# Start-up scheduling: priorities of the small parameter loads and issue order of the first RMS norm's sums of squares

A Trainium2 kernel in Tile, reviewed for correctness before it was run.

## The reference

~~~python
import math
import jax, jax.numpy as jnp
from jax import lax
import numpy as np
D_MODEL = 2048
BATCH = 1
SEQ = 512
DEPTH = 1
D_MIX = D_MODEL
C_CONV = D_MIX // 2
CONV_GROUP_DIM = 128
N_CONV_GROUPS = C_CONV // CONV_GROUP_DIM
CONV_WIDTH = 31
D_DN = D_MIX - C_CONV
DN_HEAD_DIM = 128
N_DN_HEADS = D_DN // DN_HEAD_DIM
SHORT_CONV_WIDTH = 4
CHUNK = 64
D_FF = 4 * D_MODEL
EPS = 1e-6
OFF_CONF = 0
OFF_QKV = OFF_CONF + 2 * C_CONV
OFF_Z = OFF_QKV + 3 * D_DN
OFF_B = OFF_Z + D_DN
OFF_A = OFF_B + N_DN_HEADS
D_IN = OFF_A + N_DN_HEADS
kernel_name = "hybrid_conformer_gated_deltanet_block"
def rms_norm(x, w):
    xf = x.astype(jnp.float32)
    y = xf * lax.rsqrt(jnp.mean(xf * xf, axis=-1, keepdims=True) + EPS)
    return (y * w.astype(jnp.float32)).astype(x.dtype)
def causal_depthwise_conv(x, w):
    k_width, ch = w.shape
    return lax.conv_general_dilated(
        x, w[:, None, :].astype(x.dtype), window_strides=(1,),
        padding=[(k_width - 1, 0)], dimension_numbers=("NWC", "WIO", "NWC"),
        feature_group_count=ch)
def l2_normalize(x):
    return x * lax.rsqrt(jnp.sum(x * x, axis=-1, keepdims=True) + EPS)
def conformer_conv_group(p, b_glu, dw_w, dw_b, ln_g, ln_b):
    bsz, seq, _ = p.shape
    p = p + b_glu.astype(p.dtype)
    h = p[..., :C_CONV] * jax.nn.sigmoid(p[..., C_CONV:])
    h = causal_depthwise_conv(h, dw_w) + dw_b.astype(h.dtype)
    hg = h.astype(jnp.float32).reshape(bsz, seq, N_CONV_GROUPS, CONV_GROUP_DIM)
    mu = jnp.mean(hg, axis=-1, keepdims=True)
    var = jnp.mean(jnp.square(hg - mu), axis=-1, keepdims=True)
    hn = ((hg - mu) * lax.rsqrt(var + EPS)).reshape(bsz, seq, C_CONV)
    hn = hn * ln_g.astype(jnp.float32) + ln_b.astype(jnp.float32)
    return jax.nn.silu(hn).astype(p.dtype)
def chunked_gated_delta_rule(q, k, v, g, beta):
    bsz, seq, nh, dk = q.shape
    dv = v.shape[-1]
    nc = seq // CHUNK
    q = q * (dk ** -0.5)
    def to_chunks(t):
        return t.reshape(bsz, nc, CHUNK, nh, -1).transpose(0, 3, 1, 2, 4)
    q, k, v = to_chunks(q), to_chunks(k), to_chunks(v)
    g = g.reshape(bsz, nc, CHUNK, nh).transpose(0, 3, 1, 2)
    beta = beta.reshape(bsz, nc, CHUNK, nh).transpose(0, 3, 1, 2)
    g = jnp.cumsum(g, axis=-1)
    causal = jnp.tril(jnp.ones((CHUNK, CHUNK), dtype=bool))
    strict = jnp.tril(jnp.ones((CHUNK, CHUNK), dtype=bool), -1)
    decay = jnp.exp(jnp.where(causal, g[..., :, None] - g[..., None, :], -jnp.inf))
    k_beta = k * beta[..., None]
    v_beta = v * beta[..., None]
    a = jnp.where(strict, jnp.einsum("bhncd,bhnsd->bhncs", k_beta, k) * decay, 0.0)
    eye = jnp.eye(CHUNK, dtype=jnp.float32)
    t_mat = lax.linalg.triangular_solve(eye + a, jnp.broadcast_to(eye, a.shape),
                                        left_side=True, lower=True, unit_diagonal=True)
    u = jnp.einsum("bhncs,bhnsd->bhncd", t_mat, v_beta)
    w = jnp.einsum("bhncs,bhnsd->bhncd", t_mat, k_beta * jnp.exp(g)[..., None])
    q_g = q * jnp.exp(g)[..., None]
    k_g = k * jnp.exp(g[..., -1:] - g)[..., None]
    last_decay = jnp.exp(g[..., -1])
    intra = jnp.einsum("bhncd,bhnsd->bhncs", q, k) * decay
    def step(state, inp):
        w_i, u_i, qg_i, kg_i, ld_i = inp
        v_new = u_i - jnp.einsum("bhcd,bhde->bhce", w_i, state)
        o_inter = jnp.einsum("bhcd,bhde->bhce", qg_i, state)
        state = state * ld_i[..., None, None] + jnp.einsum("bhcd,bhce->bhde", kg_i, v_new)
        return state, (v_new, o_inter)
    xs = tuple(jnp.moveaxis(t, 2, 0) for t in (w, u, q_g, k_g, last_decay))
    s0 = jnp.zeros((bsz, nh, dk, dv), jnp.float32)
    _, (v_new, o_inter) = lax.scan(step, s0, xs)
    v_new = jnp.moveaxis(v_new, 0, 2)
    o_inter = jnp.moveaxis(o_inter, 0, 2)
    o = o_inter + jnp.einsum("bhncs,bhnse->bhnce", intra, v_new)
    return o.transpose(0, 2, 3, 1, 4).reshape(bsz, seq, nh, dv)
def gated_deltanet_group(p, conv_w, a_log, dt_bias, norm_w):
    bsz, seq, _ = p.shape
    dtype = p.dtype
    qkv = jax.nn.silu(causal_depthwise_conv(p[..., :3 * D_DN], conv_w))
    qkv = qkv.astype(jnp.float32).reshape(bsz, seq, 3, N_DN_HEADS, DN_HEAD_DIM)
    q = l2_normalize(qkv[:, :, 0])
    k = l2_normalize(qkv[:, :, 1])
    v = qkv[:, :, 2]
    z = p[..., 3 * D_DN:4 * D_DN].astype(jnp.float32).reshape(bsz, seq, N_DN_HEADS, DN_HEAD_DIM)
    b_raw = p[..., 4 * D_DN:4 * D_DN + N_DN_HEADS].astype(jnp.float32)
    a_raw = p[..., 4 * D_DN + N_DN_HEADS:4 * D_DN + 2 * N_DN_HEADS].astype(jnp.float32)
    beta = jax.nn.sigmoid(b_raw)
    g = -jnp.exp(a_log.astype(jnp.float32)) * jax.nn.softplus(a_raw + dt_bias.astype(jnp.float32))
    o = chunked_gated_delta_rule(q, k, v, g, beta)
    o = o * lax.rsqrt(jnp.mean(o * o, axis=-1, keepdims=True) + EPS) * norm_w.astype(jnp.float32)
    o = o * jax.nn.silu(z)
    return o.reshape(bsz, seq, D_DN).astype(dtype)
def setup_inputs(seed: int = 0) -> dict:
    key = jax.random.key(seed)
    ks = jax.random.split(key, 20)
    f32 = jnp.float32
    x = jax.random.normal(ks[0], (BATCH, SEQ, D_MODEL), f32)
    norm1_w = 1.0 + 0.02 * jax.random.normal(ks[1], (DEPTH, D_MODEL), f32)
    w_in = jax.random.normal(ks[2], (DEPTH, D_MODEL, D_IN), f32) * D_MODEL ** -0.5
    b_glu = 0.02 * jax.random.normal(ks[3], (DEPTH, 2 * C_CONV), f32)
    conf_dw_w = jax.random.normal(ks[4], (DEPTH, CONV_WIDTH, C_CONV), f32) * CONV_WIDTH ** -0.5
    conf_dw_b = 0.02 * jax.random.normal(ks[5], (DEPTH, C_CONV), f32)
    conf_ln_g = 1.0 + 0.02 * jax.random.normal(ks[6], (DEPTH, C_CONV), f32)
    conf_ln_b = 0.02 * jax.random.normal(ks[7], (DEPTH, C_CONV), f32)
    dn_conv_w = jax.random.normal(ks[8], (DEPTH, SHORT_CONV_WIDTH, 3 * D_DN), f32) * SHORT_CONV_WIDTH ** -0.5
    dn_a_log = jnp.log(jax.random.uniform(ks[9], (DEPTH, N_DN_HEADS), f32, 1.0, 16.0))
    dt = jnp.exp(jax.random.uniform(ks[10], (DEPTH, N_DN_HEADS), f32, math.log(1e-3), math.log(1e-1)))
    dn_dt_bias = dt + jnp.log(-jnp.expm1(-dt))
    dn_norm_w = 1.0 + 0.02 * jax.random.normal(ks[11], (DEPTH, DN_HEAD_DIM), f32)
    w_out = jax.random.normal(ks[12], (DEPTH, D_MIX, D_MODEL), f32) * D_MIX ** -0.5
    norm2_w = 1.0 + 0.02 * jax.random.normal(ks[13], (DEPTH, D_MODEL), f32)
    w_mlp_up = jax.random.normal(ks[14], (DEPTH, D_MODEL, D_FF), f32) * D_MODEL ** -0.5
    w_mlp_down = jax.random.normal(ks[15], (DEPTH, D_FF, D_MODEL), f32) * D_FF ** -0.5
    final_norm_w = 1.0 + 0.02 * jax.random.normal(ks[16], (D_MODEL,), f32)
    return {"x": x, "norm1_w": norm1_w, "w_in": w_in, "b_glu": b_glu,
            "conf_dw_w": conf_dw_w, "conf_dw_b": conf_dw_b, "conf_ln_g": conf_ln_g,
            "conf_ln_b": conf_ln_b, "dn_conv_w": dn_conv_w, "dn_a_log": dn_a_log,
            "dn_dt_bias": dn_dt_bias, "dn_norm_w": dn_norm_w, "w_out": w_out,
            "norm2_w": norm2_w, "w_mlp_up": w_mlp_up, "w_mlp_down": w_mlp_down,
            "final_norm_w": final_norm_w}
def reference(x, norm1_w, w_in, b_glu, conf_dw_w, conf_dw_b, conf_ln_g, conf_ln_b,
              dn_conv_w, dn_a_log, dn_dt_bias, dn_norm_w, w_out, norm2_w,
              w_mlp_up, w_mlp_down, final_norm_w):
    h = x
    for l in range(DEPTH):
        u = rms_norm(h, norm1_w[l])
        proj = u @ w_in[l]
        conv_out = conformer_conv_group(proj[..., OFF_CONF:OFF_QKV], b_glu[l], conf_dw_w[l],
                                        conf_dw_b[l], conf_ln_g[l], conf_ln_b[l])
        dn_out = gated_deltanet_group(proj[..., OFF_QKV:], dn_conv_w[l], dn_a_log[l],
                                      dn_dt_bias[l], dn_norm_w[l])
        mix = jnp.concatenate([conv_out, dn_out], axis=-1)
        h = h + mix @ w_out[l]
        m = rms_norm(h, norm2_w[l]) @ w_mlp_up[l]
        h = h + jnp.square(jax.nn.relu(m)) @ w_mlp_down[l]
    return rms_norm(h, final_norm_w)
_drawn_inputs = setup_inputs
def setup_inputs(seed=0):
    import zlib
    import numpy as np
    out = dict(_drawn_inputs(seed))
    spreads = {}
    factors = {'norm1_w': 3.456,
     'b_glu': 29.733,
     'conf_dw_b': 20.111,
     'conf_ln_g': 45.816,
     'conf_ln_b': 56.384,
     'dn_norm_w': 6.957,
     'norm2_w': 10.61,
     'final_norm_w': 8.407}
    for name, (base, spread) in spreads.items():
        noise = np.random.default_rng([zlib.crc32(name.encode()), seed]).standard_normal(out[name].shape)
        drawn = base * np.exp(spread * noise) if base else spread * noise
        out[name] = __import__('jax').numpy.asarray(drawn.astype(out[name].dtype))
    for name, factor in factors.items():
        out[name] = (out[name] * factor).astype(out[name].dtype)
    return out
~~~

## The kernel before

This version passed the check below.

Parts that the change does not touch are left out, as marked.

~~~python
from contextlib import ExitStack
import concourse.bass as bass
import concourse.tile as tile
from concourse import mybir
from concourse.masks import make_identity
from concourse._compat import with_exitstack
F32 = mybir.dt.float32
F32R = mybir.dt.float32r
AF = mybir.ActivationFunctionType
ALU = mybir.AluOpType
AX = mybir.AxisListType
P = 128
SEQ = 512
NT = SEQ // P
D = 2048
KT = D // P
NG = 8
NH = 8
WCONV = 31
WSHORT = 4
DFF = 4 * D
FB = 512
NROWS = 22
HB = 4
ORDER = "A0 K0 K1 K2 K3 I0 K4 K5 Z0 C0 H0 C1 H1 C2 H2 C3 K6 K7 I1 H3 C4 H4 C5 H5 C6 H6 C7 H7"
EPS = 1e-6
DRAW = 5
NPK, TAPS, Y_PTK, Y_PX2 = 2, 3, 5, 1
S1, S2, S3 = 1, 1, 1
Y_CPT, Y_CPB, Y_PX, Y_XX, Y_POT, Y_PTQ = 14, 8, 2, 3, 4, 10
C_CONF = 0
C_GATE = 1024
C_Q = 2048
C_K = 3072
C_V = 4096
C_Z = 5120
C_AB = 6144
@with_exitstack
def tile_hybrid_block(ctx: ExitStack, tc: tile.TileContext, x, norm1_w, w_in, b_glu, dw_w, dw_b,
                      ln_g, ln_b, dn_conv_w, a_log, dt_bias, dn_norm_w, w_out, norm2_w, w_up,
                      w_down, final_w, out):
    nc = tc.nc
    PSUM = bass.MemoryType.PSUM
    x, out = x[0], out[0]
    w_in, w_out, w_up, w_down = w_in[0], w_out[0], w_up[0], w_down[0]
    const = ctx.enter_context(tc.tile_pool(name="const", bufs=1))
    const.tile([P, 8], F32, name="const_filler")
    act_pool = ctx.enter_context(tc.tile_pool(name="actp", bufs=2 * KT))
    w_pool = ctx.enter_context(tc.tile_pool(name="wp", bufs=4))
    dram = ctx.enter_context(tc.tile_pool(name="scratch", bufs=2, space=bass.MemoryType.DRAM))
    ps_mm = ctx.enter_context(tc.tile_pool(name="ps_mm", bufs=4, space=PSUM))
    aux_banks = ExitStack()
    ps_aux = aux_banks.enter_context(tc.tile_pool(name="ps_aux", bufs=4, space=PSUM))
    small = ctx.enter_context(tc.tile_pool(name="small", bufs=4))
    small.tile([P, 48], F32, tag="small_filler", bufs=1, name="small_filler")
    mixers = ExitStack()
    row_pool = mixers.enter_context(tc.tile_pool(name="rowp", bufs=1))
    mixc = mixers.enter_context(tc.tile_pool(name="mixc", bufs=1))
    inv_pool = mixers.enter_context(tc.tile_pool(name="inv", bufs=1))
    tmp = mixers.enter_context(tc.tile_pool(name="tmp", bufs=1))
    def tt(tag, name, shape=(P, NT, P), dtype=F32, bufs=1):
        return tmp.tile(list(shape), dtype, tag=tag, name=name, bufs=bufs)
    def bank(name):
        return ps_aux.tile([P, NT, P], F32, tag="aux", name=name)
    def bc(ap):
        return ap.unsqueeze(2).to_broadcast([P, NT, P])
    free_rows = list(range(NROWS))
    row_of = {}
    def row(name, shape=(P, SEQ)):
        i = free_rows.pop(0)
        row_of[name] = i
        return row_pool.tile(list(shape), F32, tag=f"row{i}", name=name)
    def release(name):
        free_rows.append(row_of.pop(name))
    xp = [[None] * 4 for _ in range(NT)]
    for t in range(NT):
        with tc.high_priority(offset=(1000000, 995000, 975000, 970000)[t]):
            for c in range(4):
                xp[t][c] = row(f"x{t}{c}")
                nc.sync.dma_start(xp[t][c], x[t * P:(t + 1) * P, c * 512:(c + 1) * 512])
    ident = const.tile([P, P], F32, name="ident")
    make_identity(nc, ident)
    ones = const.tile([P, P], F32, name="ones")
    nc.gpsimd.memset(ones, 1.0)
    upper = mixc.tile([P, P], F32, name="upper")
    nc.gpsimd.affine_select(out=upper, in_=ones, compare_op=ALU.is_ge, fill=0.0, base=0,
                            pattern=[[1, P]], channel_multiplier=-1)
    strict = tt("v", "strict", (P, NT, P))[:, 0]
    nc.gpsimd.affine_select(out=strict, in_=ones, compare_op=ALU.is_gt, fill=0.0, base=0,
                            pattern=[[-1, P]], channel_multiplier=1)
    strict_r = mixc.tile([P, P], F32R, name="strict_r")
    nc.gpsimd.tensor_copy(strict_r, strict)
    neg_half = const.tile([P, NT], F32, name="neg_half")
    nc.gpsimd.memset(neg_half, -0.5)
    half = const.tile([P, NT], F32, name="half")
    nc.gpsimd.memset(half, 0.5)
    NV = 2 * KT + 3 * NG + 1
    norm1_c = const.tile([P, KT], F32, name="norm1_c")
    vec_cols = const.tile([P, NV], F32, name="vec_cols")
    sc_cols = mixc.tile([P, WSHORT, 3 * NH], F32, name="sc_cols")
    dw_cols = mixc.tile([P, WCONV, NG], F32, name="dw_cols")
    n1_rows = tt("xx", "n1_rows", (P, NT, P))[:KT, 0]
    with tc.high_priority(offset=990000):
        nc.sync.dma_start(n1_rows, norm1_w[0].rearrange("(r c) -> r c", c=P))
    vec_rows = tt("kg", "vec_rows", (P, NT, P))[:NV, 0]
    r = 0
    for v in (norm2_w, b_glu, dw_b, ln_g, ln_b, dn_norm_w):
        n = v.shape[1] // P
        nc.sync.dma_start(vec_rows[r:r + n, :], v[0].rearrange("(r c) -> r c", c=P))
        r += n
    sc_rows = tt("kd", "sc_rows", (P, NT, P))[:WSHORT * 3 * NH, 0]
    nc.sync.dma_start(sc_rows, dn_conv_w[0].rearrange("t (g c) -> (t g) c", c=P))
    nr = WCONV * NG // 2
    dw_rows = tt("vr", "dw_rows", (P, NT, P))[:nr, 0:2]
    nc.sync.dma_start(dw_rows, dw_w[0].rearrange("t (g c) -> (t g) c", c=P)
                      .rearrange("(two r) c -> r two c", two=2))
    block_mask = const.tile([P, 4], F32, name="block_mask")
    nc.gpsimd.memset(block_mask, 1.0)
    nc.gpsimd.affine_select(out=block_mask, in_=block_mask, compare_op=ALU.is_ge, fill=0.0, base=0,
                            pattern=[[-32, 4]], channel_multiplier=1)
    nc.gpsimd.affine_select(out=block_mask, in_=block_mask, compare_op=ALU.is_ge, fill=0.0, base=31,
                            pattern=[[32, 4]], channel_multiplier=-1)
    def load_pair(src, shape, name, sub=nc.vector, first=False):
        with tc.high_priority(offset=980000 if first else 2500):
            raw = w_pool.tile(shape, F32, tag="wraw", bufs=3, name=f"wraw_{name}")
            nc.sync.dma_start(raw, src)
        with tc.high_priority(offset=942000 if first else 2500):
            hi = w_pool.tile(shape, F32R, tag="whi", name=f"whi_{name}")
            lo = w_pool.tile(shape, F32R, tag="wlo", name=f"wlo_{name}")
            nc.scalar.copy(hi, raw)
            sub.tensor_sub(lo, raw, hi.bitcast(F32))
        return hi, lo
    def mm3(ps, sta, mov, start, stop, more=False):
        nc.tensor.matmul(ps, lhsT=sta[0], rhs=mov[0], start=start, stop=False, skip_group_check=more)
        nc.tensor.matmul(ps, lhsT=sta[0], rhs=mov[1], start=False, stop=False, skip_group_check=more)
        nc.tensor.matmul(ps, lhsT=sta[1], rhs=mov[0], start=False, stop=stop, skip_group_check=more)
    def act_pair(name):
        return (act_pool.tile([P, SEQ], F32R, tag="act", name=f"{name}_h"),
                act_pool.tile([P, SEQ], F32R, tag="act", name=f"{name}_l"))
    def rstd_rows(pool, ss, scale, name):
        s = pool.tile([P, 1], F32, tag="rs_s", name=f"rs_s{name}")
        nc.vector.reduce_sum(s, ss, axis=AX.X)
        nc.vector.tensor_scalar(s, s, scale, EPS, ALU.mult, ALU.add)
        rr = pool.tile([P, 1], F32, tag="rs_r", name=f"rs_r{name}")
        nc.gpsimd.tensor_tensor(rr, s, neg_half[:, 0:1], ALU.pow)
        return rr
    uT = []
    def square_sum(src, dst, name, eng, tag="c0"):
        junk = tt(tag, name, (P, SEQ))
        if eng is nc.scalar:
            nc.scalar.activation(junk, src, AF.Square, accum_out=dst)
        else:
            nc.vector.scalar_tensor_tensor(junk, src, 1.0, src, ALU.mult, ALU.mult, accum_out=dst)
    for t in range(NT):
        with tc.high_priority(offset=(960000, 955000, 930000, 920000)[t]):
            ss = small.tile([P, 4], F32, tag="ss", name=f"ss{t}")
            for c in range(4):
                square_sum(xp[t][c], ss[:, c:c + 1], f"j{t}{c}", (nc.scalar, nc.vector)[c % 2], ("c0", "c1")[c % 2])
            rr = rstd_rows(small, ss, 1.0 / D, f"x{t}")
            for c in range(4):
                if c == 3:
                    nc.scalar.activation(xp[t][c], xp[t][c], AF.Copy, scale=rr)
                else:
                    (nc.gpsimd if t > 1 and c == 2 else nc.vector).tensor_scalar(xp[t][c], xp[t][c], rr, None, ALU.mult)
    def split_bank(pt, wcol, pair, toks=slice(0, SEQ)):
        hi, lo = pair[0][:, toks], pair[1][:, toks]
        flat = pt.rearrange("p n c -> p (n c)")
        nc.scalar.activation(hi, flat, AF.Copy, scale=wcol)
        nc.vector.scalar_tensor_tensor(lo, flat, wcol, hi.bitcast(F32), ALU.mult, ALU.subtract)
        return pair
    def transposes(pieces, ks, pts, place=lambda ins: ins):
        for t in range(NT):
            for pt, k in zip(pts, ks):
                place(nc.tensor.transpose(pt[:, t], pieces(k, t), ident))
    def x_columns(k, t):
        return xp[t][k // 4][:, k % 4 * P:(k % 4 + 1) * P]
    def transpose_half(i, groups):
        toks = slice(256 * i, 256 * i + 256)
        for pairs in groups:
            pts = [pool.tile([P, 2, 2, P], F32, tag=tag, name=f"pt_u{i}_{p}") for p, pool, tag in pairs]
            for t in range(2):
                for (p, _, _), pt in zip(pairs, pts):
                    for e in range(2):
                        nc.tensor.transpose(pt[:, e, t], x_columns(2 * p + e, 2 * i + t), ident)
            with tc.high_priority(offset=(940000, 910000)[i]):
                for (p, _, _), pt in zip(pairs, pts):
                    for e in range(2):
                        k = 2 * p + e
                        split_bank(pt[:, e], norm1_c[:, k:k + 1], uT[k], toks)
    with tc.high_priority(offset=953000):
        pn = ps_aux.tile([P, 512], F32, tag="aux", name="pn")
# ... lines 192 to 200 left out
    pv = ps_aux.tile([P, 512], F32, tag="aux", name="pv")
    nc.tensor.transpose(pv[:, :NV], vec_rows, ident[:NV, :NV])
    nc.vector.tensor_copy(vec_cols, pv[:, :NV])
    pvs, pvd = pv[:, 96:192], pv[:, 192:192 + 2 * nr]
    nc.tensor.transpose(pvs, sc_rows, ident[:96, :96])
    nc.vector.tensor_scalar(sc_cols.rearrange("p t g -> p (t g)"), pvs, 0.5, None, ALU.mult)
    for i in range(2):
        nc.tensor.transpose(pvd[:, i * nr:(i + 1) * nr], dw_rows[:, i], ident[:nr, :nr])
    nc.vector.tensor_scalar(dw_cols.rearrange("p t g -> p (t g)"), pvd, 0.5, None, ALU.mult)
    norm2_c = vec_cols[:, :KT]
    bglu_c = vec_cols[:, KT:2 * KT]
    dwb_c = vec_cols[:, 2 * KT:2 * KT + NG]
    half_cols = const.tile([P, 3 * NG + 1], F32, name="half_cols")
    nc.vector.tensor_scalar(half_cols[:, 0:NG], bglu_c[:, NG:], 0.5, None, ALU.mult)
    nc.vector.tensor_scalar(half_cols[:, NG:3 * NG + 1], vec_cols[:, 2 * KT + NG:], 0.5, None, ALU.mult)
    hgate_c = half_cols[:, 0:NG]
    hlng_c = half_cols[:, NG:2 * NG]
    hlnb_c = half_cols[:, 2 * NG:3 * NG]
    hdn_c = half_cols[:, 3 * NG:3 * NG + 1]
    pending = []
    pin = tc.keep_in_program_order
    def drain(kind):
        for p in list(pending):
            if p[2].startswith(kind):
                pending.remove(p)
                for _ in p[0]:
                    pass
    def start(kind, gen):
        drain(kind)
        pending.append([gen, next(gen), kind])
    def advance():
        for p in list(pending):
            p[1] -= 1
            if p[1] <= 0:
                p[1] = next(p[0], None)
                if p[1] is None:
# ... lines 237 to 240 left out
    def in_weights(col, j, name, sub=nc.vector, first=False):
        return load_pair(w_in[j * 1024:(j + 1) * 1024, col:col + P]
                         .rearrange("(k p) c -> p k c", p=P), [P, 8, P], f"{name}{j}", sub, first)
    def in_tile(col, name, sub=nc.vector):
        ps = ps_mm.tile([P, SEQ], F32, tag="mm", name=f"pin_{name}")
        for j in range(2):
            w = in_weights(col, j, name, sub)
            for k in range(8):
                mm3(ps, (w[0][:, k], w[1][:, k]), uT[8 * j + k],
                    start=(j == 0 and k == 0), stop=(j == 1 and k == 7))
                if k % 2:
                    advance()
        return ps
    def fl(t):
        return t.rearrange("p n c -> p (n c)")
    ab_raw = mixc.tile([P, KT, 16], F32, tag="ab_raw", bufs=1, name="ab_raw")
    with tc.high_priority(offset=990000):
        nc.sync.dma_start(ab_raw, w_in[:, C_AB:C_AB + 16].rearrange("(k p) c -> p k c", p=P))
    ab_w = mixc.tile([P, KT, 2, 16], F32R, tag="ab_w", bufs=1, name="ab_w")
    nc.scalar.copy(ab_w[:, :, 0], ab_raw)
    nc.vector.tensor_sub(ab_w[:, :, 1], ab_raw, ab_w[:, :, 0].bitcast(F32))
    alog = small.tile([P, NH], F32, tag="alog", bufs=1, name="alog")
    nc.sync.dma_start(alog, a_log.to_broadcast([P, NH]))
    dtb = small.tile([P, NH], F32, tag="dtb", bufs=1, name="dtb")
    nc.sync.dma_start(dtb, dt_bias.to_broadcast([P, NH]))
    def decay_products(pabT, toks):
        for k in range(KT):
            nc.tensor.matmul(pabT[:32, toks], lhsT=ab_w[:, k].rearrange("p a b -> p (a b)"),
                             rhs=uT[k][0][:, toks], start=(k == 0), stop=False)
            nc.tensor.matmul(pabT[:16, toks], lhsT=ab_w[:, k, 0], rhs=uT[k][1][:, toks],
                             start=False, stop=(k == KT - 1))
    def decay_columns(pabT):
        abT = tt("c2", "abT", (P, SEQ))
        nc.scalar.copy(abT[:32], pabT[:32])
        pab = ps_aux.tile([P, NT, 2, 16], F32, tag="aux", name="pab")
# ... lines 276 to 278 left out
        ab = mixc.tile([P, NT, 16], F32, tag="ab", bufs=1, name="ab")
        nc.vector.tensor_copy(ab, pab[:, :, 0])
        nc.vector.tensor_add(ab, pab[:, :, 1], ab)
        def st(name, shape=(P, NT, NH)):
            return mixc.tile(list(shape), F32, tag=name, bufs=1, name=name)
# ... lines 284 to 298 left out
        poly = st("poly")
        nc.vector.tensor_scalar(poly, s2, 2.0 / 19, 2.0 / 17, ALU.mult, ALU.add)
        for m in (15, 13, 11, 9, 7, 5, 3, 1):
            nc.vector.tensor_mul(poly, poly, s2)
# ... lines 303 to 308 left out
        nc.vector.scalar_tensor_tensor(glog, za, -1.0, ea.unsqueeze(1).to_broadcast([P, NT, NH]),
                                       ALU.mult, ALU.mult)
        gh = mixc.tile([P, 2, NT, NH], F32R, tag="gh", bufs=1, name="gh")
        nc.scalar.copy(gh[:, 0], glog)
        nc.vector.tensor_sub(gh[:, 1], glog, gh[:, 0].bitcast(F32))
        pg = ps_aux.tile([P, 3, NT, NH], F32, tag="aux", name="pg")
# ... lines 315 to 317 left out
        nc.scalar.activation(eg, pg, AF.Exp)
        return beta, gh.bitcast(F32), eg
    def conv_group(g, pa, pgt):
        th = tt("c0", f"cth{g}")
        nc.scalar.activation(fl(th), pgt, AF.Tanh, bias=hgate_c[:, g:g + 1], scale=0.5)
        av = tt("c1", f"cav{g}")
        nc.scalar.activation(fl(av), pa, AF.Identity, bias=bglu_c[:, g:g + 1])
        hh = tt("c2", f"chh{g}", (P, SEQ))
        nc.vector.scalar_tensor_tensor(hh, fl(th), 1.0, fl(av), ALU.add, ALU.mult)
        acc = tt("c3", f"cacc{g}", (P, SEQ))
        nc.scalar.activation(acc, hh, AF.Identity, scale=dw_cols[:, WCONV - 1, g:g + 1],
                             bias=dwb_c[:, g:g + 1])
        for j in range(1, WCONV):
            nc.vector.scalar_tensor_tensor(acc[:, j:], hh[:, :SEQ - j],
                                           dw_cols[:, WCONV - 1 - j, g:g + 1], acc[:, j:],
                                           ALU.mult, ALU.add)
            if j % TAPS == 0:
                yield 2
        yield Y_CPT
        pt = bank(f"cpt{g}")
        for t in range(NT):
            pin(nc.tensor.transpose(pt[:, t], acc[:, t * P:(t + 1) * P], ident))
        stats = small.tile([P, NT, nc.vector.BN_STATS_DIM], F32, tag="bst", bufs=2, name=f"bst{g}")
        mv = small.tile([P, NT, 2], F32, tag="mv", bufs=2, name=f"mv{g}")
# ... lines 342 to 344 left out
        vs = small.tile([P, NT], F32, tag="vs", bufs=2, name=f"vs{g}")
        nc.vector.tensor_scalar(vs, mv[:, :, 1], EPS, None, ALU.add)
        rs = small.tile([P, NT], F32, tag="crs", bufs=2, name=f"crs{g}")
        with ahead():
            nc.gpsimd.tensor_tensor(rs, vs, neg_half[:, 0:NT], ALU.pow)
        hn = tt("c4", f"chn{g}")
        for t in range(NT):
            nc.vector.tensor_scalar(hn[:, t], pt[:, t], mv[:, t, 0:1], rs[:, t:t + 1],
                                    ALU.subtract, ALU.mult)
        yield Y_CPB
        pb = bank(f"cpb{g}")
        for t in range(NT):
            pin(nc.tensor.transpose(pb[:, t], hn[:, t], ident))
        xh = tt("c1", f"cxh{g}")
        nc.scalar.activation(xh, pb, AF.Identity, scale=hlng_c[:, g:g + 1],
                             bias=hlnb_c[:, g:g + 1])
        th2 = tt("c0", f"cth2{g}")
        nc.scalar.activation(th2, xh, AF.Tanh)
        mixes[g] = row(f"mix{g}")
        nc.vector.scalar_tensor_tensor(mixes[g], fl(th2), 1.0, fl(xh), ALU.add, ALU.mult)
    def short_conv(ps, which, h, tag, acc):
        af = fl(acc)
        gi = which * NH + h
        nc.scalar.activation(af, ps, AF.Copy, scale=sc_cols[:, WSHORT - 1, gi:gi + 1])
        for j in range(1, WSHORT):
            nc.vector.scalar_tensor_tensor(af[:, j:], ps[:, :SEQ - j],
                                           sc_cols[:, WSHORT - 1 - j, gi:gi + 1], af[:, j:],
                                           ALU.mult, ALU.add)
        th = tt("d0", f"{tag}th{h}")
        nc.scalar.activation(th, acc, AF.Tanh)
        nc.vector.scalar_tensor_tensor(acc, th, 1.0, acc, ALU.add, ALU.mult)
        return acc
    def ahead():
        return tc.high_priority(offset=600)
    def square_sums(ps, ss, h, name):
        for t in range(NT):
            junk = tt("sj", f"{name}j{h}{t}", (P, P))
            nc.scalar.activation(junk, ps[:, t], AF.Square, accum_out=ss[:, t:t + 1])
    def head_keys(h, pk):
        pd = bank(f"pd{h}")
        def decay_sums(i):
            ug = tt("ug", f"ug{h}{i}", dtype=F32R)
            with ahead():
                (nc.gpsimd, nc.vector)[i].tensor_mul(ug, upper.unsqueeze(1).to_broadcast([P, NT, P]),
                                                     bc(glog_split[:, i, :, h]))
            return ug
        def add_sums(i, ug):
            pin(nc.tensor.matmul(fl(pd), lhsT=strict_r, rhs=fl(ug), start=(i == 0), stop=(i == 1)))
        add_sums(0, decay_sums(0))
        k = row(f"k{h}", (P, NT, P))
# ... lines 395 to 400 left out
        nc.scalar.activation(dec, pd, AF.Exp)
        with ahead():
            nc.gpsimd.tensor_mul(dec, dec, upper.unsqueeze(1).to_broadcast([P, NT, P]))
        yield Y_PTK
        ptk = bank(f"ptk{h}")
        for t in range(NT):
            pin(nc.tensor.transpose(ptk[:, t], k[:, t], ident))
        kss = small.tile([P, NT], F32, tag="kss", bufs=HB + 2, name=f"kss{h}")
        square_sums(ptk, kss, h, "k")
        nc.vector.tensor_scalar(kss, kss, EPS, None, ALU.add)
        br = small.tile([P, 2, NT], F32, tag="br", bufs=HB + 2, name=f"br{h}")
        nc.vector.reciprocal(br[:, 0], kss)
        nc.vector.tensor_mul(br[:, 0], br[:, 0], beta[:, :, h])
        nc.vector.tensor_scalar(br[:, 1], br[:, 0], -1.0, None, ALU.mult)
        pkk = bank(f"pkk{h}")
        for t in range(NT):
            pin(nc.tensor.matmul(pkk[:, t], lhsT=k[:, t], rhs=k[:, t], start=True, stop=True))
        na = row(f"na{h}", (P, NT, P))
        for t in range(NT):
            nc.vector.scalar_tensor_tensor(na[:, t], pkk[:, t], br[:, 1, t:t + 1], dec[:, t],
                                           ALU.mult, ALU.mult)
        kn = small.tile([P, NT], F32, tag="kn", bufs=HB + 2, name=f"kn{h}")
        with ahead():
            nc.gpsimd.tensor_tensor(kn, kss, half, ALU.pow)
        keys[h] = (k, dec, na, kn, br)
    def invert_blocks(bt, keys):
        n = HB * NT * 4
        size, step = P * NT * P, 32 * NT * P + 32
        src = dram.tile([HB, 4 * step], F32, tag="blk_in", name=f"blk_in{bt}")
        dst = blocks[bt] = dram.tile([HB * 4, 32, NT, 32], F32, tag="blk_out", name=f"blk_out{bt}")
        a = inv_pool.tile([n, 32, 32], F32, tag="inv_a", name=f"inv_a{bt}")
        for i, key in enumerate(keys):
            nc.gpsimd.dma_start(src[i, :size].rearrange("(s t c) -> s t c", t=NT, c=P), key[2])
        diag = (src.rearrange("h (b r) -> (h b) r", r=step)[:, :step - 32]
                .rearrange("q (s t c) -> q t s c", t=NT, c=P)[:, :, :, :32])
        for t in range(NT):
            nc.gpsimd.dma_start(a[t * 4 * HB:(t + 1) * 4 * HB], diag[:, t])
        g = inv_pool.tile([n, 32, 32], F32, tag="inv_g", name=f"inv_g{bt}")
# ... lines 439 to 441 left out
        for j in range(31):
            w = 31 - j
            tm = inv_pool.tile([n, 256], F32, tag="inv_t", bufs=1, name=f"inv_t{bt}_{j}")
            tv = tm[:, :(j + 1) * w].rearrange("n (m i) -> n m i", i=w)
            pin(nc.gpsimd.tensor_mul(tv, a[:, j:j + 1, j + 1:].to_broadcast([n, j + 1, w]),
                                     g[:, :j + 1, j:j + 1].to_broadcast([n, j + 1, w])))
            pin(nc.gpsimd.tensor_add(g[:, :j + 1, j + 1:], g[:, :j + 1, j + 1:], tv))
            yield 2 if 6 <= j < 25 else 1
        for t in range(NT):
            nc.gpsimd.dma_start(dst[:, :, t], g[t * 4 * HB:(t + 1) * 4 * HB])
    def read_blocks(h):
        y = tt("y", f"y{h}")
# ... lines 454 to 457 left out
        b0 = h % HB * 4
        with ahead():
            nc.gpsimd.memset(xx, 0.0)
            read = nc.gpsimd.dma_start(yc, blocks[h // HB][b0:b0 + 4].rearrange("b s t c -> (b s) t c"))
            if h != HB - 1:
                pin(read)
            nc.gpsimd.tensor_mul(y.rearrange("p t (b c) -> p t b c", c=32),
                                 yc.unsqueeze(2).to_broadcast([P, NT, 4, 32]),
                                 block_mask.unsqueeze(1).unsqueeze(3).to_broadcast([P, NT, 4, 32]))
        return y, yc, xx
    def transpose_blocks(yc, xx):
        for block, col in ((0, 0), (2, 32), (0, 64), (1, 96)):
            rows = slice(32 * block, 32 * block + 32)
            pin(nc.vector.transpose(xx[rows, :, col:col + 32], yc[rows]))
    def delta_head(h, key, pq, pvv):
        e_c, e_s, e_l = (eg[:, i, :, h] for i in range(3))
# ... lines 474 to 483 left out
        ss = small.tile([P, NT], F32, tag="dss", bufs=2, name=f"dss{h}")
        ptq = bank(f"ptq{h}")
        for t in range(NT):
            pin(nc.tensor.transpose(ptq[:, t], q[:, t], ident))
        square_sums(ptq, ss, h, "q")
        def query_scales():
            nc.vector.tensor_scalar(ss, ss, EPS, None, ALU.add)
            rt = small.tile([P, NT], F32, tag="rt", bufs=2, name=f"rt{h}")
            with ahead():
                nc.gpsimd.tensor_tensor(rt, ss, neg_half[:, 0:NT], ALU.pow)
            cq = small.tile([P, 2, NT], F32, tag="cq", bufs=2, name=f"cq{h}")
            nc.vector.tensor_scalar(cq[:, 0], rt, P ** -0.5, None, ALU.mult)
            nc.vector.tensor_mul(cq[:, 1], cq[:, 0], e_c)
            return cq
        if not late:
            cq = query_scales()
        ptv = bank(f"ptv{h}")
        for t in range(NT):
            pin(nc.tensor.transpose(ptv[:, t], v[:, t], ident))
        vr = tt("vr", f"vr{h}")
        for t in range(NT):
            nc.scalar.activation(vr[:, t], ptv[:, t], AF.Copy, scale=kn[:, t:t + 1])
        ptk = bank(f"ptk2{h}")
        for t in range(NT):
            pin(nc.tensor.transpose(ptk[:, t], k[:, t], ident))
        kg = tt("kg", f"kg{h}")
        for t in range(NT):
# ... lines 511 to 514 left out
        if late:
# ... lines 516 to 520 left out
            yield Y_XX
        else:
            yield Y_PX2
        for b in (32, 64):
            m, lo = (P, 0) if b == 32 else (b, b)
            x0 = 0 if b == 32 else 64
            pp = ps_aux.tile([P, NT, 64], F32, tag="aux", name=f"pp{h}")
            for t in range(NT):
                pin(nc.tensor.matmul(pp[lo:, t], lhsT=na[:m, t, lo:], rhs=xx[:m, t, x0:x0 + 64],
                                     start=True, stop=True))
            pc = tt("pc", f"pc{h}", (P, NT, 64))
            nc.scalar.copy(pc[lo:], pp[lo:])
            pz = ps_aux.tile([64, NT, 64], F32, tag="aux", name=f"pz{h}")
            yield S1
            for t in range(NT):
                right = y[lo:, t].rearrange("p (n h b) -> p n h b", h=2, b=b)[:, :, 1]
                pin(nc.tensor.matmul(pz[:, t], lhsT=pc[lo:, t], rhs=right, start=True, stop=True))
            for n in range(64 // b):
                r0 = 2 * b * n
# ... lines 540 to 546 left out
        for t in range(NT):
            pin(nc.tensor.matmul(pw[:, t], lhsT=kg[:, t], rhs=y[:, t], start=True, stop=True))
        nw = tt("xx", f"nw{h}")
        nc.scalar.activation(nw, pw, AF.Copy, scale=-1.0)
        pqk = bank(f"pqk{h}")
        for t in range(NT):
            pin(nc.tensor.matmul(pqk[:, t], lhsT=k[:, t], rhs=q[:, t], start=True, stop=True))
        it = tt("v", f"it{h}")
        nc.vector.tensor_mul(it, pqk, dec)
# ... lines 556 to 560 left out
        def values(t):
            pus[t] = ps_aux.tile([P, 4, P], F32, tag="aux", name=f"pu{h}{t}")
            pin(nc.tensor.matmul(pus[t][:, 0], lhsT=y[:, t], rhs=vr[:, t], start=True, stop=(t == 0)))
        def inside(t):
            pin(nc.tensor.matmul(pos[t][:, 2], lhsT=it[:, t], rhs=vn[:, t], start=True, stop=True))
            if t:
                nc.vector.scalar_tensor_tensor(o[:, t], pos[t][:, 2], cq[:, 0, t:t + 1], o[:, t],
                                               ALU.mult, ALU.add)
            else:
                nc.vector.tensor_scalar(o[:, t], pos[t][:, 2], cq[:, 0, t:t + 1], None, ALU.mult)
        values(0)
        s_prev = None
        for t in range(NT):
            if t:
                pin(nc.tensor.matmul(pus[t][:, 0], lhsT=nw[:, t], rhs=s_prev, start=False, stop=True))
            nc.scalar.activation(vn[:, t], pus[t][:, 0], AF.Copy, scale=br[:, 0, t:t + 1])
            pos[t] = po = ps_aux.tile([P, 4, P], F32, tag="aux", name=f"po{h}{t}")
            if t:
                pin(nc.tensor.matmul(po[:, 0], lhsT=q[:, t], rhs=s_prev, start=True, stop=True))
                nc.scalar.activation(o[:, t], po[:, 0], AF.Copy, scale=cq[:, 1, t:t + 1])
                inside(t - 1)
            yield S2
            if t < NT - 1:
                pin(nc.tensor.matmul(po[:, 1], lhsT=kd[:, t], rhs=vn[:, t], start=True, stop=True))
                s_new = tt("s", f"s{h}{t}", (P, P), bufs=2)
                if t:
                    nc.vector.scalar_tensor_tensor(s_new, s_prev, e_l[:, t:t + 1], po[:, 1],
                                                   ALU.mult, ALU.add)
                else:
                    nc.vector.tensor_copy(s_new, po[:, 1])
                s_prev = s_new
# ... lines 592 to 594 left out
        osum = small.tile([P, NT], F32, tag="osum", bufs=2, name=f"osum{h}")
        square_sums(o, osum, h, "o")
        nc.vector.tensor_scalar(osum, osum, 1.0 / P, EPS, ALU.mult, ALU.add)
        ors = small.tile([P, NT], F32, tag="ors", bufs=2, name=f"ors{h}")
        with ahead():
            nc.gpsimd.tensor_tensor(ors, osum, neg_half[:, 0:NT], ALU.pow)
        for t in range(NT):
# ... lines 602 to 604 left out
        for t in range(NT):
            pin(nc.tensor.transpose(pt[:, t], o[:, t], ident))
        mixes[NG + h] = row(f"mix{NG + h}")
        nc.vector.scalar_tensor_tensor(mixes[NG + h], fl(pt), hdn_c, fl(gates[h]), ALU.mult, ALU.mult)
    def z_gate(pz, h):
        th = tt("d0", f"zth{h}")
        nc.scalar.activation(fl(th), pz, AF.Tanh, scale=0.5)
        z = tt("z", f"z{h}")
        nc.vector.scalar_tensor_tensor(fl(z), fl(th), 1.0, pz, ALU.add, ALU.mult)
        return z
    mixes = [None] * (NG + NH)
    keys = [None] * NH
    gates = [None] * NH
    blocks = [None] * (NH // HB)
    for op in ORDER.split():
        kind, r = op[0], int(op[1])
        if kind == "A":
            pabT = ps_mm.tile([P, SEQ], F32, tag="mm", name="pabT")
            pk = ps_mm.tile([P, SEQ], F32, tag="mm", name="pin_k0")
# ... lines 624 to 633 left out
        elif kind == "K":
            if r:
                pk = in_tile(C_K + r * P, f"k{r}", nc.gpsimd if r < NPK else nc.vector)
            start(f"key{r}", head_keys(r, pk))
        elif kind == "I":
# ... lines 639 to 643 left out
        elif kind == "Z":
            drain("head")
            gates[r] = z_gate(in_tile(C_Z + r * P, f"z{r}"), r)
        else:
            pq = in_tile(C_Q + r * P, f"q{r}")
            pvv = in_tile(C_V + r * P, f"v{r}")
# ... lines 650 to 653 left out
    def split_mix(k):
# ... lines 655 to 657 left out
        release(f"mix{k}")
        return hi, lo
    h1 = [[None] * 4 for _ in range(2)]
    ss2 = [small.tile([P, 4], F32, tag=f"ss2{t}", bufs=1, name=f"ss2{t}") for t in range(NT)]
# ... lines 662 to 672 left out
    for dc in range(4):
        ds = slice(dc * 512, (dc + 1) * 512)
        ps = [ps_mm.tile([P, SEQ], F32, tag="mm", name=f"po{dc}{t}") for t in range(NT)]
# ... lines 676 to 695 left out
        if dc == 0:
            mixers.close()
            h1_pool = ctx.enter_context(tc.tile_pool(name="h1p", bufs=1, reuse_waits="tile"))
            mlp = ctx.enter_context(tc.tile_pool(name="mlp", bufs=1, reuse_waits="tile"))
        for c in range(2):
            h1[c][dc] = h1_pool.tile([P, 2, SEQ], F32, tag=f"h1{c}{dc}", name=f"h1_{c}{dc}")
        for t in range(NT):
            nc.sync.dma_start(h1_row(t, dc), x[t * P:(t + 1) * P, ds])
            nc.vector.tensor_add(h1_row(t, dc), ps[t], h1_row(t, dc))
            junk = mlp.tile([P, SEQ], F32, tag="m1", bufs=2, name=f"j2{t}{dc}")
            nc.scalar.activation(junk, h1_row(t, dc), AF.Square, accum_out=ss2[t][:, dc:dc + 1])
    norm2_columns(range(12, KT))
    r_diag = mlp.tile([P, NT, P], F32, tag="m1", bufs=2, name="r_diag")
# ... lines 709 to 711 left out
    pr = ps_aux.tile([P, SEQ], F32, tag="aux", name="pr")
    nc.tensor.matmul(pr, lhsT=ones, rhs=fl(r_diag), start=True, stop=True)
    r_rows = mlp.tile([P, SEQ], F32, tag="r_rows", name="r_rows")
    nc.scalar.copy(r_rows, pr)
    aux_banks.close()
    ps_pair = ctx.enter_context(tc.tile_pool(name="ps_pair", bufs=2, space=PSUM, reuse_waits="tile"))
    NFB = DFF // FB
    def up_block(fb, out):
        ps = [ps_mm.tile([P, SEQ], F32, tag="mm", name=f"pu{fb}_{j}") for j in range(4)]
        for u in range(KT // 2):
# ... lines 722 to 728 left out
            if u == KT // 2 - 1:
                with tc.high_priority(offset=4000):
                    for j in range(4):
                        m1 = mlp.tile([P, SEQ], F32, tag="m1", bufs=2, name=f"m1{fb}_{j}")
# ... lines 733 to 735 left out
    def split_sums(a, fb):
        def split(src, i):
            hi = mlp.tile([P, 2, 256], F32R, tag=f"sh{i}", name=f"sh{fb}_{i}")
            lo = mlp.tile([P, 2, 256], F32R, tag=f"sl{i}", name=f"sl{fb}_{i}")
# ... lines 740 to 743 left out
        s1 = mlp.tile([P, 2, 256], F32, tag="s1", name=f"s1_{fb}")
# ... lines 745 to 756 left out
    def down_block(fb, left):
        for c in range(2):
            def raw(kh, nh, name):
                with tc.high_priority(offset=2500):
                    w = mlp.tile([P, 2, 512], F32, tag="wd", bufs=DRAW, name=f"{name}_{fb}{c}")
# ... lines 762 to 765 left out
            def split(src, i):
                with tc.high_priority(offset=2500):
                    hi = w_pool.tile([P, 2, 512], F32R, tag="whi", name=f"whi_d{fb}{c}{i}")
                    lo = w_pool.tile([P, 2, 512], F32R, tag="wlo", name=f"wlo_d{fb}{c}{i}")
                    nc.scalar.copy(hi, src)
                    nc.vector.tensor_sub(lo, src, hi.bitcast(F32))
                return hi, lo
            def sub(dst, x, y):
                with tc.high_priority(offset=2500):
                    nc.vector.tensor_sub(dst, x, y)
# ... lines 776 to 785 left out
            def pair(name):
                return ps_pair.tile([P, 2, SEQ], F32, tag="pair", name=f"{name}{fb}{c}")
# ... lines 788 to 799 left out
            t2 = mlp.tile([P, 2, 512], F32, tag="wd", bufs=DRAW, name=f"wdt_{fb}{c}")
# ... lines 801 to 830 left out
    def take_last(j, m1):
        m2 = mlp.tile([P, SEQ], F32, tag="m1", bufs=2, name=f"m2_{j}")
        nc.scalar.activation(m2, m1, AF.Square)
        hi = mlp.tile([P, SEQ], F32R, tag=f"sh{j}", name=f"hh{j}")
        lo = mlp.tile([P, SEQ], F32R, tag=f"sl{j}", name=f"hl{j}")
# ... lines 836 to 839 left out
    for fb in range(NFB):
        if fb < NFB - 1:
            a = mlp.tile([P, 4, 2, 256], F32, tag="quarters", name=f"a{fb}")
# ... lines 843 to 858 left out
    for dc in range(4):
        for u in range(2):
            r0 = (NFB - 1) * FB + u * 256
            with tc.high_priority(offset=2500):
                raw = w_pool.tile([P, 2, 512], F32, tag="wraw", bufs=3, name=f"wraw_l{dc}{u}")
# ... lines 864 to 871 left out
    for i in range(2):
        f = w_pool.tile([P, 2, 512], F32, tag="wraw", bufs=3, name=f"fw{i}")
# ... lines 874 to 876 left out
    ss3 = [small.tile([P, 4], F32, tag=f"ss2{t}", bufs=1, name=f"ss3{t}") for t in range(NT)]
    for t in range(NT):
        cs = slice(t * P, (t + 1) * P)
        for dc in range(4):
            ps = ps_mm.tile([P, SEQ], F32, tag="mm", name=f"pl{t}{dc}")
# ... lines 882 to 886 left out
            junk = mlp.tile([P, SEQ], F32, tag="m1", bufs=2, name=f"j3{t}{dc}")
# ... lines 888 to 900 left out
_INS = ["x", "norm1_w", "w_in", "b_glu", "conf_dw_w", "conf_dw_b", "conf_ln_g", "conf_ln_b",
        "dn_conv_w", "dn_a_log", "dn_dt_bias", "dn_norm_w", "w_out", "norm2_w", "w_mlp_up",
        "w_mlp_down", "final_norm_w"]
def kernel(**inputs):
# ... lines 905 to 911 left out
    for name in _INS:
        a = _np.ascontiguousarray(inputs[name])
        arrays[f"in_{name}"] = a
        args.append(nc.dram_tensor(f"in_{name}", a.shape, _mybir.dt.from_np(a.dtype),
                                   kind="ExternalInput").ap())
    o = nc.dram_tensor("out_0", (1, SEQ, D), _mybir.dt.float32, kind="ExternalOutput").ap()
# ... lines 918 to 922 left out
~~~

## The change

The change tunes the opening of the kernel, where the x tiles, the first weights and the small parameter vectors compete for the sync DMA queue. The norm1 rows move up behind the first x tile, the a/b projection columns move down between the third and fourth x tiles, and the remaining vector rows and convolution taps get an explicit place just after x. The squares of the second token tile are pinned with `tc.keep_in_program_order`, so that the scheduler keeps them where the code puts them on ScalarE and VectorE. No arithmetic, shape or buffer changes.

~~~diff
--- before.py
+++ after.py
@@ -99,22 +99,25 @@
     vec_cols = const.tile([P, NV], F32, name="vec_cols")
     sc_cols = mixc.tile([P, WSHORT, 3 * NH], F32, name="sc_cols")
     dw_cols = mixc.tile([P, WCONV, NG], F32, name="dw_cols")
     n1_rows = tt("xx", "n1_rows", (P, NT, P))[:KT, 0]
-    with tc.high_priority(offset=990000):
+    with tc.high_priority(offset=997000):
         nc.sync.dma_start(n1_rows, norm1_w[0].rearrange("(r c) -> r c", c=P))
     vec_rows = tt("kg", "vec_rows", (P, NT, P))[:NV, 0]
     r = 0
-    for v in (norm2_w, b_glu, dw_b, ln_g, ln_b, dn_norm_w):
-        n = v.shape[1] // P
-        nc.sync.dma_start(vec_rows[r:r + n, :], v[0].rearrange("(r c) -> r c", c=P))
-        r += n
+    with tc.high_priority(offset=965000):
+        for v in (norm2_w, b_glu, dw_b, ln_g, ln_b, dn_norm_w):
+            n = v.shape[1] // P
+            nc.sync.dma_start(vec_rows[r:r + n, :], v[0].rearrange("(r c) -> r c", c=P))
+            r += n
     sc_rows = tt("kd", "sc_rows", (P, NT, P))[:WSHORT * 3 * NH, 0]
-    nc.sync.dma_start(sc_rows, dn_conv_w[0].rearrange("t (g c) -> (t g) c", c=P))
+    with tc.high_priority(offset=965000):
+        nc.sync.dma_start(sc_rows, dn_conv_w[0].rearrange("t (g c) -> (t g) c", c=P))
     nr = WCONV * NG // 2
     dw_rows = tt("vr", "dw_rows", (P, NT, P))[:nr, 0:2]
-    nc.sync.dma_start(dw_rows, dw_w[0].rearrange("t (g c) -> (t g) c", c=P)
-                      .rearrange("(two r) c -> r two c", two=2))
+    with tc.high_priority(offset=965000):
+        nc.sync.dma_start(dw_rows, dw_w[0].rearrange("t (g c) -> (t g) c", c=P)
+                          .rearrange("(two r) c -> r two c", two=2))
     block_mask = const.tile([P, 4], F32, name="block_mask")
     nc.gpsimd.memset(block_mask, 1.0)
     nc.gpsimd.affine_select(out=block_mask, in_=block_mask, compare_op=ALU.is_ge, fill=0.0, base=0,
                             pattern=[[-32, 4]], channel_multiplier=1)
@@ -143,20 +146,22 @@
         nc.vector.tensor_scalar(s, s, scale, EPS, ALU.mult, ALU.add)
         rr = pool.tile([P, 1], F32, tag="rs_r", name=f"rs_r{name}")
         nc.gpsimd.tensor_tensor(rr, s, neg_half[:, 0:1], ALU.pow)
         return rr
+    pin = tc.keep_in_program_order
     uT = []
     def square_sum(src, dst, name, eng, tag="c0"):
         junk = tt(tag, name, (P, SEQ))
         if eng is nc.scalar:
-            nc.scalar.activation(junk, src, AF.Square, accum_out=dst)
-        else:
-            nc.vector.scalar_tensor_tensor(junk, src, 1.0, src, ALU.mult, ALU.mult, accum_out=dst)
+            return nc.scalar.activation(junk, src, AF.Square, accum_out=dst)
+        return nc.vector.scalar_tensor_tensor(junk, src, 1.0, src, ALU.mult, ALU.mult, accum_out=dst)
     for t in range(NT):
         with tc.high_priority(offset=(960000, 955000, 930000, 920000)[t]):
             ss = small.tile([P, 4], F32, tag="ss", name=f"ss{t}")
             for c in range(4):
-                square_sum(xp[t][c], ss[:, c:c + 1], f"j{t}{c}", (nc.scalar, nc.vector)[c % 2], ("c0", "c1")[c % 2])
+                sq = square_sum(xp[t][c], ss[:, c:c + 1], f"j{t}{c}", (nc.scalar, nc.vector)[c % 2], ("c0", "c1")[c % 2])
+                if t == 1:
+                    pin(sq)
             rr = rstd_rows(small, ss, 1.0 / D, f"x{t}")
             for c in range(4):
                 if c == 3:
                     nc.scalar.activation(xp[t][c], xp[t][c], AF.Copy, scale=rr)
@@ -217,9 +222,8 @@
     hlng_c = half_cols[:, NG:2 * NG]
     hlnb_c = half_cols[:, 2 * NG:3 * NG]
     hdn_c = half_cols[:, 3 * NG:3 * NG + 1]
     pending = []
-    pin = tc.keep_in_program_order
     def drain(kind):
         for p in list(pending):
             if p[2].startswith(kind):
                 pending.remove(p)
@@ -253,9 +257,9 @@
         return ps
     def fl(t):
         return t.rearrange("p n c -> p (n c)")
     ab_raw = mixc.tile([P, KT, 16], F32, tag="ab_raw", bufs=1, name="ab_raw")
-    with tc.high_priority(offset=990000):
+    with tc.high_priority(offset=972000):
         nc.sync.dma_start(ab_raw, w_in[:, C_AB:C_AB + 16].rearrange("(k p) c -> p k c", p=P))
     ab_w = mixc.tile([P, KT, 2, 16], F32R, tag="ab_w", bufs=1, name="ab_w")
     nc.scalar.copy(ab_w[:, :, 0], ab_raw)
     nc.vector.tensor_sub(ab_w[:, :, 1], ab_raw, ab_w[:, :, 0].bitcast(F32))
~~~

## The check

The check is the build for the chip, then a run in the instruction-level simulator with its race detector on. The run must end, and the outputs must be finite and agree with the reference within bounds. The ways it can end:

A. it passes
B. a data race: two accesses to the same memory (SBUF, PSUM or DRAM) that nothing orders, a PSUM bank conflict among them
C. a semaphore race: a wait that different increments can meet, or an increment or clear that is not ordered with a wait and can change what the wait sees
D. deadlock or hang: instructions wait on each other for ever, whether the build finds the cycle, the simulator stops, or the run times out
E. NaN or inf turns up in an output or on the way
F. wrong values: finite, but they differ from the reference by more than the check allows
G. a read of memory that was never written or still holds another tile's data, or an access out of bounds
H. the build refuses the kernel: no space, an operand or instruction that the hardware rules do not allow, or a check of the builder such as low-precision accumulation
I. the chip stops the program with an error

## The review, before the run

The diff changes three things: priorities of DMAs on `nc.sync`, four pinned instructions, and the return value of `square_sum`. Tile derives the data dependencies from tile accesses, so a priority can reorder ready work but cannot remove a dependency. The risks left are a cycle over slots or pins, a name or return-value error, and a tile whose contents depend on arrival order.

**Pins (most doubtful).** `pin(sq)` applies at t == 1 to j10 and j12 on ScalarE and to j11 and j13 on VectorE.
- The junk tags are `("c0", "c1")[c % 2]` with one buffer each. ScalarE writes c0 in the order j00, j02, j10, j12, and VectorE writes c1 in the order j01, j03, j11, j13. Slot order already forces that sequence.
- Under the weak reading, where pinned instructions stay ordered among themselves, the new edges run along this order. The next VectorE pin is in `transpose_blocks`, far later.
- Under the strong reading, a pinned instruction follows everything earlier on its engine. Then j10 follows the t=0 `AF.Copy, scale=rr`, and j11 follows the t=0 reduction and scalings.
- Those need `rr`, which comes from the GpSimd `pow` and needs only `neg_half` and `s`. None of them needs anything from t=1, so there is no cycle.
- A single chain across engines would also run in program order only.

**Return value.** Both branches now return the engine call, as `pin(nc.tensor.transpose(...))` and `pin(nc.gpsimd.tensor_mul(...))` already rely on. The `accum_out` form is new to `pin`, as is ScalarE in the code shown. This is the place that deserves the least trust, although nothing shown suggests a different return type.

**Name scope.** `pin` moves up and its old line goes. All uses shown come after the new definition, and the nested functions close over the same name.

**Slots of the moved loads.**
- `n1_rows` ("xx"), `vec_rows` ("kg"), `sc_rows` ("kd") and `dw_rows` ("vr") are each the first tile of a one-buffer tag in the code shown. An earlier first write waits for no slot.
- Later tiles such as `kg{h}` and `vr{h}` still wait for the release after the parameter transposes.
- `ab_raw` has its own tag in `mixc`, so moving it from 990000 to 972000 only delays its arrival. `ab_w` waits for it through the tracked read.

**Coverage.**
- `vec_rows` receives 16 + 16 + 8 + 8 + 8 + 1 = 57 rows, and NV = 2·16 + 24 + 1 = 57. `r` still advances inside the loop, so the slices stay disjoint and complete.
- `sc_rows` has 96 rows. `dw_rows` has 124 rows in two halves, as before. No unwritten byte becomes readable.

**PSUM.** `pv` uses columns 0–56, 96–191 and 192–439 of 512, unchanged. Its transposes read rows that now have an explicit early priority. The aux tag keeps its code order, and its inputs do not depend on any later aux tile.

**In-place normalisation.** `xp[t][c]` is scaled after its square is read. `rr` depends on all four `accum_out` columns, and the tracker sees the read and write of each tile. `ss`, `rs_s` and `rs_r` have four buffers for four token tiles.

**DMA queue.** The resulting priorities are x0 1000000, norm1 997000, x1 995000, first weights 980000, x2 975000, ab 972000, x3 970000, vectors 965000. The gaps are thousands of steps. The x destinations are 16 of 22 distinct rows, and `wraw` has three buffers. No moved DMA waits on compute, so it cannot block the queue ahead of a load that this compute needs. The Trainium skill's page "DMA: Bandwidth & Descriptors" warns that one queue does not order two DMAs' completions. Here the moved destinations are disjoint and each reader waits through Tile.

**Numerics.** The same instructions run on the same engines with the same operands, and the accumulation order inside each sum is unchanged. The previous version passed with this arithmetic.

**Capacity.** No tile, tag or pool size changes.

Chances: A 94%, B 1%, C 1%, D 2%, E 0.3%, F 0.5%, G 0.4%, H 0.6%, I 0.2%.

Forecast: A.

## The result

The version passed the check. It also gave the right result on a Trainium2 chip.

## Which parts matter

Each of these was run through the same check:

- the change without its part at lines 103 to 103 (from `with tc.high_priority(offset=990000):`) of the kernel before: passed the check
- the change without its part at lines 107 to 116 (from `for v in (norm2_w, b_glu, dw_b, ln_g, ln_b, dn_norm_w):`) of the kernel before: passed the check

## Why

The change edits only order. The destinations, shapes, dtypes, pools and arithmetic are the same before and after, and Tile takes the data dependencies from the tile accesses rather than from the priorities.

**The pinned squares.** `pin(sq)` under `if t == 1:` reaches four calls, c = 0 to 3: two on ScalarE with junk tag "c0", two on VectorE with "c1".
- Each junk tile has one buffer and is written by the square alone; nothing reads it. The slot that a t = 1 square waits for is held by an earlier square in code order, and it is free once that square is done.
- The square's input `xp[t][c]` comes from a load that waits for no compute, because the sixteen x tiles take sixteen different row tags at the start. Its `ss` tile has four buffers for four trips.
- So each thing a pinned square waits for was written earlier in the code. The same holds for the t = 0 work ahead of it: its loads, `neg_half`, and the slots of `rs_s` and `rs_r`, which have four buffers each. With both true, an order edge into a pinned square that follows the code closes no cycle here, whether the pin binds pinned instructions among themselves or against all earlier work on the engine. Which of these it does is not shown.
- A pin placed on an instruction whose slot is released only by later code would be different if the holder's last reader were pinned behind it on the same engine: the waiter would come first and the holder's last reader after it.

**The return value and the name.** Both branches of `square_sum` now return the engine call, so `pin` gets an instruction on both engines. Returning from one branch only would have handed `pin` a None on the other. The definition `pin = tc.keep_in_program_order` moved above the loop. Left at its old place, it would have been a local name used before assignment.

**The moved loads.** `n1_rows`, `vec_rows`, `sc_rows` and `dw_rows` are, in the code shown, the first tiles of "xx", "kg", "kd" and "vr", so an early first write displaces nothing. Later tiles of these tags, such as `kg{h}` and `vr{h}`, stand after the parameter transposes in the code and wait for the earlier tiles' release. `ab_raw` has a tag of its own; its move from 990000 to 972000 lets it land later, and `nc.scalar.copy(ab_w[:, :, 0], ab_raw)` still waits for it.

**Coverage.** The loop over six vectors was indented as a whole, with `r += n` still inside. It fills 16 + 16 + 8 + 8 + 8 + 1 = 57 rows, and NV is 57. With `r += n` outside the loop, every vector would land from row 0, rows 16 to 56 would stay unwritten, and the transpose into `pv[:, :NV]` would read them.

**Arithmetic.** The squares stay on the same engines with the same operands, and `reduce_sum` still adds the same four columns, so the values do not depend on the schedule.

**What the runs decide.** The whole change passed. It also passed without the new `n1_rows` priority and, in a separate run, without the priorities on the vector and tap loads. Neither of these two parts is therefore needed for a pass, and neither alone hides a fault in the rest that the check would find.

**What they do not settle.** The pins and the `ab_raw` move were not run alone or left out. None of the slips named above was run. No timing is shown, so whether the start became faster is open.

## On a chip

A simulator pass is no proof for the chip; the Trainium skill's page "DMA: Bandwidth & Descriptors" says that sharing a queue does not order two DMAs' completions. Here the result shown includes a correct run on a Trainium2 chip, and by the code the moved loads write disjoint tiles whose readers wait through Tile. How the new order changes the time on the chip rests on nothing shown.

## The review in hindsight

The forecast was right. The deciding step was to treat priorities as a choice among ready work and then to look for a cycle where the change adds or moves order: the pins, checked under a weak and a strong reading, with "Slot order already forces that sequence", and the moved loads, checked for slots and for a wait on compute in the sync queue. The count of 57 rows against NV closed the other place where an edit of indentation could have done harm.

The two readings of the pin were handled case by case, listing what the t = 0 work needs. Under the strong reading that list is needed, because a cycle could also pass through work that the pin puts ahead of the square. Put together: the junk tiles have no reader, and the waits of the pinned squares and of the t = 0 work before them all point to earlier code, so the added order forms no cycle. The return type of the `accum_out` calls was named as the least trusted place; the passing build settles that `pin` accepts them.

## What to carry to other kernels

When a change moves only priorities of loads under Tile, check each moved destination for an earlier tile of its tag whose release needs later work, and check that every reader goes through the tracked tile. When it pins instructions, check that everything they wait for, slots included, stands earlier in the code, and check the same for the work that the pin may put ahead of them. When a loop is re-indented under a new `with`, recount the rows it fills. Do not count on a shared DMA queue to order completions; the skill's DMA page says it does not.
